# A change to a kernel

A Trainium2 kernel in Tile. Each change is traced through the code before it is run; then its result is given, and at the end why.

## The inputs

From the reference program:

~~~python
D_MODEL = 2048
BATCH = 1
SEQ = 256
DEPTH = 2
N_MIXERS = 4
ROPE_THETA = 500000.0
ROT_FRACTION = 4
NORM_EPS = 1e-6
NEG_INF = -1e30
Q_BLOCK = 128
MOBA_HEADS = D_MODEL // 128
MOBA_HEAD_DIM = 128
MOBA_BLOCK = 256
MOBA_TOPK = 3
MOBA_Q_CHUNK = 32
MLA_HEADS = D_MODEL // 128
MLA_Q_RANK = D_MODEL // 4
MLA_KV_RANK = D_MODEL // 4
MLA_NOPE_DIM = 128
MLA_ROPE_DIM = 64
MLA_V_DIM = 128
SWA_HEADS = D_MODEL // 64
SWA_KV_HEADS = SWA_HEADS // 8
SWA_HEAD_DIM = 64
SWA_WINDOW = 128
DIFF_HEADS = D_MODEL // 256
DIFF_HEAD_DIM = 128
D_FF = ((8 * D_MODEL // 3 + 255) // 256) * 256
CONV_WIDTH = 3
kernel_name = 'hybrid_moba_mla_swa_diff_convffn'
F32 = jnp.float32
~~~

The reference program's inputs, by name, type and shape:

~~~text
x: float32 [1, 256, 2048]
attn_norm: float32 [2, 2048]
ffn_norm: float32 [2, 2048]
moba_wq: float32 [1, 2048, 2048]
moba_wk: float32 [1, 2048, 2048]
moba_wv: float32 [1, 2048, 2048]
moba_gq: float32 [1, 128]
moba_gk: float32 [1, 128]
moba_wo: float32 [1, 2048, 2048]
mla_wq_a: float32 [1, 2048, 512]
mla_g_qa: float32 [1, 512]
mla_wq_b: float32 [1, 512, 3072]
mla_wkv_a: float32 [1, 2048, 576]
mla_g_kva: float32 [1, 512]
mla_wkv_b: float32 [1, 512, 4096]
mla_g_qn: float32 [1, 128]
mla_g_kn: float32 [1, 128]
mla_g_qr: float32 [1, 64]
mla_g_kr: float32 [1, 64]
mla_wo: float32 [1, 2048, 2048]
swa_wq: float32 [0, 2048, 2048]
swa_wk: float32 [0, 2048, 256]
swa_wv: float32 [0, 2048, 256]
swa_gq: float32 [0, 64]
swa_gk: float32 [0, 64]
swa_sinks: float32 [0, 32]
swa_wo: float32 [0, 2048, 2048]
diff_wq: float32 [0, 2048, 2048]
diff_wk: float32 [0, 2048, 2048]
diff_wv: float32 [0, 2048, 2048]
diff_gq: float32 [0, 128]
diff_gk: float32 [0, 128]
diff_lq1: float32 [0, 128]
diff_lk1: float32 [0, 128]
diff_lq2: float32 [0, 128]
diff_lk2: float32 [0, 128]
diff_g_sub: float32 [0, 256]
diff_wo: float32 [0, 2048, 2048]
ffn_w_gate: float32 [2, 2048, 5632]
ffn_w_up: float32 [2, 2048, 5632]
ffn_conv_w: float32 [2, 3, 5632]
ffn_conv_b: float32 [2, 5632]
ffn_w_down: float32 [2, 5632, 2048]
~~~

## The kernel

This version passes the check below. Parts that the changes do not touch are left out, as marked.

~~~python
import math
from contextlib import ExitStack
import numpy as np
import concourse.bass as bass
import concourse.tile as tile
from concourse import mybir
from concourse._compat import with_exitstack
F32 = mybir.dt.float32
F32R = mybir.dt.float32r
BF16 = mybir.dt.bfloat16
AF = mybir.ActivationFunctionType
ALU = mybir.AluOpType
PSUM = bass.MemoryType.PSUM
P = 128
S = 256
D = 2048
NT = S // P
KD = D // P
H = 16
DFF = 5632
NF = DFF // P
EPS = 1e-6
NEG = -1e30
MOBA_SCALE = 128 ** -0.5
MLA_SCALE = 192 ** -0.5
KVN = 288
C_AN, C_FN, C_GQA, C_GKVA, C_GQN, C_GKN, C_CW = 0, 32, 64, 68, 72, 73, 74
C_CB = C_CW + 6 * NF
C_END = C_CB + 2 * NF
T_MC, T_MS, T_LC, T_LS = 0, 64, 128, 256
T_END = 384
G_Q, G_K, G_QR, G_KR = 0, 128, 256, 320
G_END = 384
AHEAD_UNITS = 3
PAIRS = 3
AHEAD_PIECES = 4
BY_PIECE = 5
WO_OPEN, WO_OPEN2 = 4, 8
H_CUT = 12
def halves(o):
    return o.rearrange("p (t s) -> p t s", t=2)
def woven(o):
    return o.rearrange("p t s -> p s t")
def unwoven(o):
    return o.rearrange("p (s t) -> p t s", t=2)
MLA_WEIGHTS = {"k": "mla_wkn", "q": "mla_wqn", "v": "mla_wv", "r": "mla_wqr"}
MLA_ORDER = [
# ... lines 48 to 51 left out
    def __init__(self, tiles):
        self.tiles = tuple(tiles)
    def __getitem__(self, at):
        p, k, *rest = at
        return self.tiles[k >= H_CUT][(p, k - H_CUT * (k >= H_CUT), *rest)]
class Stream:
    def __init__(self, nc, raw_pool, part_pool, units, by_two):
        self.by_two = by_two
        self.nc, self.raw_pool, self.part_pool = nc, raw_pool, part_pool
        self.units = units
        self.pieces = [(u, i, n) for u, (_, k, n) in enumerate(units) for i in range(k)]
        self.raw, self.parts = {}, {}
        self.loaded = self.split_to = 0
    def load(self, upto):
        while self.loaded < min(upto, len(self.units)):
            u = self.loaded
            src, k, n = self.units[u]
            t = self.raw_pool.tile([P, 4 * 512], F32, name="raw")
            step = n if u < BY_PIECE else k * n
            for c in range(0, k * n, step):
                self.nc.sync.dma_start(t[:, c : c + step], src[:, c : c + step])
            self.raw[u] = t
            self.loaded += 1
    def begin(self, load_x):
        ends = (2, 2, 3, 4, 6, 6, 8, 8, 10, 10, 13, 16)
        load_x(0, 1)
        at = 1
        for u in range(AHEAD_UNITS):
            src, k, n = self.units[u]
            self.raw[u] = t = self.raw_pool.tile([P, 4 * 512], F32, name="raw")
# ... lines 82 to 89 left out
    def split(self, upto):
        while self.split_to < min(upto, len(self.pieces)):
            i = self.split_to
            u, j, n = self.pieces[i]
            self.load(u + AHEAD_UNITS)
            k = 2 if i % 2 == 0 and self.by_two(i) else 1
            if i % 2 == 0:
                self.pair = [
                    self.part_pool.tile([P, 2 * 512], F32R, name=name) for name in ("whi", "wlo")
# ... lines 99 to 113 left out
    def take(self, i):
        return self.parts.pop(i)
@with_exitstack
def trunk(ctx: ExitStack, tc: tile.TileContext, a, out):
    nc = tc.nc
    const = ctx.enter_context(tc.tile_pool(name="const", bufs=1))
    keep = ctx.enter_context(tc.tile_pool(name="keep", bufs=1))
    raw_pool = ctx.enter_context(tc.tile_pool(name="raw", bufs=AHEAD_UNITS))
    part_pool = ctx.enter_context(tc.tile_pool(name="parts", bufs=PAIRS))
    small = ctx.enter_context(tc.tile_pool(name="small", bufs=4))
    ps_acc = ctx.enter_context(tc.tile_pool(name="ps_acc", bufs=4, space=PSUM))
    ps_tp = ctx.enter_context(tc.tile_pool(name="ps_tp", bufs=2, space=PSUM))
    ps_sc = ctx.enter_context(tc.tile_pool(name="ps_sc", bufs=2, space=PSUM))
    ctx.enter_context(tc.manual_schedule())
    mm = nc.tensor.matmul
    def units_of(name, n=512):
        w = a[name]
        return [(w[u], w.shape[2] // n, n) for u in range(w.shape[0])]
    def grouped(name, per, g):
        return units_of(name)[g * per : (g + 1) * per]
# ... lines 134 to 141 left out
    units += units_of("mla_wq_a")
    for kind, g in MLA_ORDER:
        units += grouped(MLA_WEIGHTS[kind], 1, g)
    units += units_of("mla_wo")
    units += units_of("ffn_gu1")
    units += units_of("ffn_down1")
    assert len(units) == 370
    def by_two(i):
        return 24 <= i < 4 * 48 or 4 * 196 <= i < 4 * 222
    ws = Stream(nc, raw_pool, part_pool, units, by_two)
    att = ExitStack()
    att_pool = att.enter_context(tc.tile_pool(name="att", bufs=2))
    xT = keep.tile([P, KD, S], F32, name="xT")
    par = const.tile([P, C_END], F32, name="par")
    ones = const.tile([P, 1], F32, name="ones")
    nc.gpsimd.memset(ones, 1.0)
    zeros = const.tile([P, 256], BF16, name="zeros")
    nc.vector.memset(zeros, 0.0)
    idle = ps_sc.tile([P, 512], F32, name="sc")
    for _ in range(20):
        mm(idle[:, :S], zeros[:, :P], zeros, start=True, stop=True)
    warm = const.tile([P, 1], F32, name="warm")
# ... lines 164 to 166 left out
    tab = const.tile([P, T_END], F32, name="tab")
    gains = const.tile([P, G_END], F32, name="gains")
    head_gain = const.tile([P, 2], F32, name="head_gain")
    turned_tab = att_pool.tile([P, 2, 2 * NT, 32], F32, name="turned_tab", bufs=1)
    def load_gain(name, off):
        src = a[name]
        n = src.shape[1]
        nc.sync.dma_start(
            gains[:, off : off + n],
            bass.AP(tensor=src.tensor, offset=src.offset, ap=[[0, P], [1, n]]),
        )
    def load_moba():
        nc.sync.dma_start(tab[:, :T_LC], a["tab"][:, :T_LC])
        for i, (name, off) in enumerate((("moba_gq", G_Q), ("moba_gk", G_K))):
            load_gain(name, off)
            src = a[name]
            nc.sync.dma_start(
                head_gain[:, i : i + 1],
                bass.AP(tensor=src.tensor, offset=src.offset, ap=[[1, P], [1, 1]]),
            )
    def load_rest():
        nc.sync.dma_start(par[:, C_CW:], a["par"][:, C_CW:])
        nc.sync.dma_start(tab[:, T_LC:], a["tab"][:, T_LC:])
        load_gain("mla_g_qr", G_QR)
        load_gain("mla_g_kr", G_KR)
    def gained(dst, c, sn, rot, off):
        g = gains[:, off : off + rot]
        hf = rot // 2
        def over(s):
            return s[:, None, :].to_broadcast([P, NT, s.shape[1]])
        tc_ = tab[:, c : c + NT * rot].rearrange("p (t r) -> p t r", t=NT)
        ts_ = tab[:, sn : sn + NT * rot].rearrange("p (t r) -> p t r", t=NT)
        nc.vector.tensor_tensor(dst[:, :NT], tc_, over(g), op=ALU.mult)
        nc.vector.tensor_tensor(dst[:, NT:, :hf], ts_[:, :, :hf], over(g[:, hf:]), op=ALU.mult)
        nc.vector.tensor_tensor(dst[:, NT:, hf:], ts_[:, :, hf:], over(g[:, :hf]), op=ALU.mult)
    def moba_gains():
        nc.gpsimd.memset(head_gain[:32, :], 1.0)
        for i, off in enumerate((G_Q, G_K)):
            gained(turned_tab[:, i], T_MC, T_MS, 32, off)
    ident = const.tile([P, P], F32, name="ident")
# ... lines 207 to 211 left out
    mhalf = const.tile([P, 16], F32, name="mhalf")
    nc.gpsimd.memset(mhalf, -0.5)
    mask = const.tile([P, 2 * P], F32, name="mask")
# ... lines 215 to 219 left out
    def table_for(f):
        nc.scalar.activation(warm, ones, f)
    quanta = []
    side, ahead, release = {}, {}, {}
    def at(q, f, *args):
        side.setdefault(q, []).append((f, args))
    def freeing(q, f, *args):
        release.setdefault(q, []).append((f, args))
    def first(q, f, *args):
        ahead.setdefault(q, []).append((f, args))
    def add(f, *args):
        quanta.append((f, args))
        return len(quanta) - 1
    def tok_major(state, lhs, kt, k_last, t_hi, t_lo, n):
        if kt == 0:
            state["acc"] = [ps_acc.tile([P, 512], F32, name="acc") for _ in range(NT)]
        src = lhs()
        def product(t, part):
            w = halves(t_lo if part == 1 else t_hi)[:, :, : n // 2]
            mm(
                state["acc"][t][:, :n], src[:, kt, t, int(part == 2)], woven(w),
                start=kt == 0 and part == 0, stop=kt == k_last and part == 2,
            )
        if state.get("first") and kt == 0:
            order = [(t, part) for part in range(3) for t in range(NT)]
        else:
# ... lines 246 to 248 left out
    def open_bank(state):
        state["acc"] = ps_acc.tile([P, 512], F32, name="acc")
    def feat_major(state, rhs, k0, k_last, first, t_hi, t_lo, n, half=0):
        if first and half == 0 and "acc" not in state:
            open_bank(state)
        src = rhs()
        o = state["acc"][:, half * S : (half + 1) * S]
        for k in range(n // P):
            kt = k0 + k
            w_hi, w_lo = t_hi[:, k * P : (k + 1) * P], t_lo[:, k * P : (k + 1) * P]
            hi, lo = (woven(src[:, kt, :, part]) for part in range(2))
            mm(o, w_hi, hi, start=first and k == 0, stop=False, skip_group_check=True)
            mm(o, w_hi, lo, start=False, stop=False, skip_group_check=True)
            mm(o, w_lo, hi, start=False, stop=kt == k_last, skip_group_check=True)
    def feat_wide(state, rhs, k0, k_last, first, t_hi, t_lo, n):
# ... lines 264 to 267 left out
        for k in range(n // P):
            kt = k0 + k
            w_hi, w_lo = t_hi[:, k * P : (k + 1) * P], t_lo[:, k * P : (k + 1) * P]
            mm(
                o, w_hi, src[:, kt].rearrange("p t a s -> p (a s) t"),
                start=first and k == 0, stop=kt == k_last, skip_group_check=True,
            )
            mm(
# ... lines 276 to 278 left out
    class Norm:
        def __init__(self, gain_col, spread):
            self.gain_col, self.spread = gain_col, spread
            self.h, self.sq, self.kept = None, {}, None
        def high(self, j):
            if self.h is None:
                self.h = Tokens(
                    keep.tile([P, k * 2 * S], F32R, name=name)
                    .rearrange("p (k t a s) -> p k t a s", k=k, t=NT, a=2)
                    for k, name in ((H_CUT, "h"), (KD - H_CUT, "h_end"))
                )
            g = par[:, self.gain_col + j : self.gain_col + j + 1]
            nc.scalar.activation(self.h[:, j, :, 0], halves(xT[:, j, :]), AF.Copy, scale=g)
        def low(self, j):
            g = par[:, self.gain_col + j : self.gain_col + j + 1]
            hi, lo = self.h[:, j, :, 0], self.h[:, j, :, 1]
            nc.vector.scalar_tensor_tensor(
                lo, halves(xT[:, j, :]), g, hi.bitcast(F32), op0=ALU.mult, op1=ALU.subtract
            )
        def scaled(self, j):
            self.high(j)
            self.low(j)
        def square(self, j):
            if j == 0:
                self.acc = small.tile([P, S], F32, name="nacc", bufs=1)
                nc.scalar.activation(self.acc, xT[:, j, :], AF.Square)
            else:
                self.sq[j] = small.tile([P, S], F32, name="nsq", bufs=3)
                nc.scalar.activation(self.sq[j], xT[:, j, :], AF.Square)
        def total(self, j):
            if j:
                nc.vector.tensor_tensor(self.acc, self.acc, self.sq.pop(j), op=ALU.add)
        def squares4(self, i):
            t = att_pool.tile([P, 4, S], F32, name=f"sq4{min(i, 1)}", bufs=1)
            nc.scalar.activation(t, xT[:, 4 * i : 4 * i + 4, :], AF.Square)
            if i == 0:
                self.acc4 = t
            self.sq4 = t
        def total4(self, i):
            if i < 4:
                nc.vector.tensor_tensor(self.acc4, self.acc4, self.sq4, op=ALU.add)
                return
            self.acc = small.tile([P, S], F32, name="nacc", bufs=1)
            nc.vector.tensor_reduce(
                out=self.acc, in_=self.acc4.rearrange("p k s -> p s k"), op=ALU.add,
                axis=mybir.AxisListType.X,
            )
        def plan(self, q, j):
            at(q, self.high, j)
            at(q, self.square, j)
            at(q + 1, self.low, j)
            at(q + 1, self.total, j)
        def now(self, j):
            self.high(j)
            self.square(j)
            self.low(j)
            self.total(j)
        def sums(self):
            self.rstd = column_rstd(self.acc, 1.0 / D, self.kept)
        def rows(self):
            self.rstd_b = spread_rows(self.rstd) if self.spread else None
    def column_rstd(acc, inv_n, kept=None):
        st = ps_tp.tile([P, 512], F32, name="tp")
        for t in range(NT):
            mm(st[:, t : t + 1], acc[:, t * P : (t + 1) * P], ones, start=True, stop=True)
        ms = small.tile([P, NT], F32, name="ms")
        nc.vector.tensor_scalar(ms, st[:, :NT], inv_n, EPS, op0=ALU.mult, op1=ALU.add)
        r = small.tile([P, NT], F32, name="rstd")
        nc.gpsimd.tensor_tensor(r, ms, mhalf[:, :NT], op=ALU.pow)
        if kept is not None:
            for f, o in kept:
                nc.vector.tensor_scalar(o, ms, EPS / (f * f), None, op0=ALU.mult)
        return r
    def spread_rows(r):
        pb = ps_tp.tile([P, 512], F32, name="tp")
        for t in range(NT):
            nc.tensor.transpose(
                pb[:, t * P : (t + 1) * P], r[:, t : t + 1].to_broadcast([P, P]), ident
            )
        rb = small.tile([P, S], F32, name="rstd_b", bufs=1)
        nc.scalar.copy(rb, pb[:, :S])
        return rb
    def residual(state, j, half):
        x = halves(xT[:, j, :])
        for i in range(2) if half is None else (half,):
            acc = unwoven(state["acc"][:, i * S : (i + 1) * S])
            nc.vector.tensor_tensor(x, x, acc, op=ALU.add)
    def store(j):
        nc.sync.dma_start(out[:, j, :], xT[:, j, :])
    def last_tile(state):
        x = halves(xT[:, KD - 1, :])
        acc = unwoven(state["acc"][:, :S])
        o = halves(out[:, KD - 1, :])
        for t, queue in enumerate((nc.sync, nc.scalar)):
            nc.vector.tensor_tensor(x[:, t], x[:, t], acc[:, t], op=ALU.add)
            queue.dma_start(o[:, t], x[:, t])
    class Heads:
        early, last = 0, 1
        def __init__(self, state, n_heads, dh, tabs, scale, gain, factor=1.0, eps=None):
            self.eps = eps
            self.state, self.n, self.dh = state, n_heads, dh
            self.tabs, self.scale, self.gain, self.factor = tabs, scale, gain, factor
        def evac(self):
            n, dh = self.n, self.dh
            if dh == P:
                self.x = att_pool.tile([P, NT, n, dh], F32, name="qk", bufs=2)
# ... lines 385 to 394 left out
        def squares(self):
            self.sq = att_pool.tile([P, NT * self.n, self.dh], F32, name="sq", bufs=1)
            nc.scalar.activation(self.sq, self.x.rearrange("p t n d -> p (t n) d"), AF.Square)
        def squared(self):
            n = NT * self.n
            self.ms = small.tile([P, 16], F32, name="hms")[:, :n]
            nc.vector.tensor_reduce(
                out=self.ms, in_=self.sq, op=ALU.add, axis=mybir.AxisListType.X
            )
        def sums(self):
# ... lines 405 to 418 left out
            self.r = small.tile([P, 16], F32, name="hr" if self.dh == P else "rr")[:, :n]
            nc.gpsimd.tensor_tensor(self.r, self.ms, mhalf[:, :n], op=ALU.pow)
        def inverse(self):
            n = NT * self.n
            self.inv = small.tile([P, 16], F32, name="hinv", bufs=2)[:, :n]
            nc.vector.reciprocal(self.inv, self.r)
        def over(self, other, i0):
            r = self.r.rearrange("p (t n) -> p t n", t=NT)[:, :, i0 : i0 + other.n]
            o = other.inv.rearrange("p (t n) -> p t n", t=NT)
            nc.vector.tensor_tensor(r, r, o, op=ALU.mult)
            x = self.x[:, :, i0 : i0 + other.n]
            nc.vector.tensor_tensor(
                x, x, r[:, :, :, None].to_broadcast([P, NT, other.n, self.dh]), op=ALU.mult
            )
        def scaled(self):
            n = NT * self.n
            x = self.x.rearrange("p t n d -> p (t n) d")
            nc.vector.tensor_tensor(
                x, x, self.r[:, :, None].to_broadcast([P, n, self.dh]), op=ALU.mult
            )
        def rotate(self, stage):
# ... lines 440 to 443 left out
            x = self.x
            def over(s):
                return s[:, :, None, :].to_broadcast([P, NT, n, s.shape[2]])
            ct, st = tab_[:, :NT], tab_[:, NT:]
            if stage == 0:
                self.rot_parts = [
                    att_pool.tile([P, NT, n, rot], F32, name=name, bufs=1) for name in ("ro1", "ro2")
                ]
            t1, t2 = self.rot_parts
            def second(a, b):
                nc.vector.tensor_tensor(
                    t2[:, :, :, a], x[:, :, :, b], over(st[:, :, a]), op=ALU.mult
                )
            low, high = slice(0, hf), slice(hf, rot)
            if stage == 0:
                nc.vector.tensor_tensor(t1, x[:, :, :, :rot], over(ct), op=ALU.mult)
            if stage == self.early:
                second(low, high)
            if stage == 1:
                second(high, low)
            if stage == self.last:
                nc.vector.tensor_tensor(x[:, :, :, :rot], t1, t2, op=ALU.add)
        def turned(self, pair, i0):
            tp = ps_tp.tile([P, 512], F32, name="tp")
            flat = self.x.rearrange("p t n d -> p t (n d)")
            for i in range(2):
                for t in range(NT):
                    c = (i0 + i) * P
                    nc.tensor.transpose(
                        tp[:, (i * NT + t) * P : (i * NT + t + 1) * P], flat[:, t, c : c + P], ident
                    )
            pair["tp"] = tp
        def turned_out(self, dst, tp, i0):
            o = dst[:, i0 : i0 + 2, :].rearrange("p a s -> p (a s)")
            nc.scalar.activation(o, tp, AF.Copy, scale=self.gain())
    def three(o, w_hi, w_lo, m_hi, m_lo, start, stop):
        mm(o, w_hi, m_hi, start=start, stop=False)
        mm(o, w_hi, m_lo, start=False, stop=False)
        mm(o, w_lo, m_hi, start=False, stop=stop)
    class Head:
        def __init__(self, h, qT, kT, v, i, oT, scale, rope=None, parts=False):
            self.h, self.qT, self.kT, self.v, self.i = h, qT, kT, v, i
            self.oT, self.scale, self.rope, self.parts = oT, scale, rope, parts
        def factor(self):
            heads, i = self.scale
            return heads().r.rearrange("p (t n) -> p t n", t=NT)[:, :, i]
        def scores(self):
            sc = ps_sc.tile([P, 512], F32, name="sc")
            qT, kT, i = self.qT(), self.kT(), self.i
            if self.parts:
                (q0, q1), (k0, k) = qT, kT
                mm(sc[:, :P], q0[:, i], k0[:, i], start=True, stop=True)
                three(sc[:, P : 3 * P], q1[:, 0, i], q1[:, 1, i], k[:, 0, i], k[:, 1, i], True, True)
            else:
# ... lines 498 to 504 left out
        def biased(self):
            self.s = att_pool.tile([P, 3 * P], F32, name="s", bufs=3)
            self.st = small.tile([P, 8], F32, name="sst")
            for c, n, k in ((0, P, 0), (P, S, 1)):
                nc.vector.tensor_tensor_reduce(
                    out=self.s[:, c : c + n], in0=self.sc[:, c : c + n], in1=mask[:, 2 * P - n :],
                    scale=1.0, scalar=-3e38, op0=ALU.add, op1=ALU.max,
                    accum_out=self.st[:, k : k + 1],
                )
            nc.vector.scalar_tensor_tensor(
                self.st[:, 2:4], self.st[:, 0:2], -1.0, self.factor(), op0=ALU.mult, op1=ALU.mult
            )
        def exps(self):
            for c, n, k in ((0, P, 0), (P, S, 1)):
                nc.scalar.activation(
                    self.s[:, c : c + n], self.s[:, c : c + n], AF.Exp,
                    bias=self.st[:, 2 + k : 3 + k], scale=self.factor()[:, k : k + 1],
                    accum_out=self.st[:, 4 + k : 5 + k],
                )
        def normal(self):
            nc.vector.reciprocal(self.st[:, 6:8], self.st[:, 4:6])
            for c, n, k in ((0, P, 0), (P, S, 1)):
                nc.vector.tensor_scalar(
                    self.s[:, c : c + n], self.s[:, c : c + n], self.st[:, 6 + k : 7 + k], None,
                    op0=ALU.mult,
                )
        def turn(self):
            tp = ps_tp.tile([P, 512], F32, name="tp")
            for c in range(3):
                nc.tensor.transpose(tp[:, c * P : (c + 1) * P], self.s[:, c * P : (c + 1) * P], ident)
            self.tp = tp
        def turned(self):
            self.pT = att_pool.tile([P, 2, S], F32R, name="pT", bufs=2)
            self.pT1 = att_pool.tile([P, P], F32, name="pT1", bufs=2)
            hi, lo = self.pT[:, 0], self.pT[:, 1]
            nc.scalar.copy(hi, self.tp[:, :S])
            nc.scalar.copy(self.pT1, self.tp[:, S : 3 * P])
            nc.vector.tensor_tensor(lo, self.tp[:, :S], hi.bitcast(F32), op=ALU.subtract)
        def values(self):
            o = ps_sc.tile([P, 512], F32, name="sc")
            v = self.v()
            vs = slice(self.i * P, (self.i + 1) * P)
            v0, v1 = v
            three(o[:, :S], v0[:, 0, vs], v0[:, 1, vs], self.pT[:, 0], self.pT[:, 1], True, False)
            mm(o[:, P:S], v1[:, vs], self.pT1, start=False, stop=True)
            self.o = o
        def parted(self):
            oT = self.oT()
            hi, lo = oT[:, self.h, :, 0], oT[:, self.h, :, 1]
            o = halves(self.o[:, :S])
            nc.scalar.copy(hi, o)
            nc.vector.tensor_tensor(lo, o, hi.bitcast(F32), op=ALU.subtract)
        def plan(self, q, q_values):
            at(q, self.scores)
            freeing(q + 1, self.biased)
            at(q + 2, self.exps)
            at(q + 3, self.normal)
            at(q + 6, self.turn)
            freeing(q + 7, self.turned)
            at(q_values, self.values)
            freeing(q_values + 1, self.parted)
    n1 = Norm(C_AN, False)
    env = {}
    def moba_tiles(g):
        if g == 0:
            env["oT"] = att_pool.tile([P, H, NT, 2, P], F32R, name="oT", bufs=1)
        env["qT", g] = (
            att_pool.tile([P, 4, P], F32, name="q0", bufs=1),
            att_pool.tile([P, 2, 4, P], F32R, name="q1", bufs=1),
        )
        env["kT", g] = (
            att_pool.tile([P, 4, P], F32, name="k0", bufs=1),
            att_pool.tile([P, 2, 4, S], F32R, name="k", bufs=1),
        )
        env["v", g] = (
            att_pool.tile([P, 2, 512], F32R, name="v"), att_pool.tile([P, 512], F32, name="v1"),
        )
    def whole(o, src, gain):
        if gain is None:
            nc.scalar.copy(o, src)
        else:
            nc.scalar.activation(o, src, AF.Copy, scale=gain)
    def low_part(hi, lo, src, gain):
        if gain is None:
            nc.vector.tensor_tensor(lo, src, hi.bitcast(F32), op=ALU.subtract)
        else:
            nc.vector.scalar_tensor_tensor(
                lo, src, gain, hi.bitcast(F32), op0=ALU.mult, op1=ALU.subtract
            )
    def in_parts(hi, lo, src, gain):
        whole(hi, src, gain)
        low_part(hi, lo, src, gain)
    def queries_out(dst, tp, i0, gain):
        q0, q1 = dst
        src = tp.rearrange("p (a t s) -> p a t s", a=2, t=NT)
        hi, lo = q1[:, 0, i0 : i0 + 2], q1[:, 1, i0 : i0 + 2]
        whole(hi, src[:, :, 1], gain)
        whole(q0[:, i0 : i0 + 2], src[:, :, 0], gain)
        low_part(hi, lo, src[:, :, 1], gain)
    def keys_out(dst, tp, i0, gain):
        k0, k = dst
        src = tp.rearrange("p (a s) -> p a s", a=2)
        hi, lo = k[:, 0, i0 : i0 + 2], k[:, 1, i0 : i0 + 2]
        whole(hi, src, gain)
        whole(k0[:, i0 : i0 + 2], src[:, :, :P], gain)
        low_part(hi, lo, src, gain)
    def evac_parts(state, key, scale):
        v0, v1 = env[key]
        hi, lo = halves(v0[:, 0]), halves(v0[:, 1])
        first_, second = (unwoven(state["acc"][t][:, :512]) for t in range(NT))
        r = [scale()[:, t : t + 1] for t in range(NT)] if scale else [None] * NT
        whole(hi, first_, r[0])
        low_part(hi, lo, first_, r[0])
        whole(halves(v1), second, r[1])
    def plan_turns(q, hs, out):
        for i0 in (0, 2):
            pair = {}
            at(q + i0 // 2, hs.turned, pair, i0)
            freeing(q + i0 // 2 + 1, lambda p=pair, i0=i0: out(p["tp"], i0))
    at(-1, n1.scaled, 0)
    eps_qk = const.tile([P, 2, NT], F32, name="eps_qk")
# ... lines 626 to 629 left out
    for g in range(4):
        for kind in "qkv":
            state = {"first": g == 0 and kind == "q"}
            for kt in range(KD):
                q = add(tok_major, state, lambda: n1.h, kt, KD - 1)
                if g == 0 and kind == "q" and kt + 1 < KD:
                    first(q + 1, n1.scaled, kt + 1)
            if g == 0 and kind == "q":
                for i in range(4):
                    at(q + 5 + 3 * i, n1.squares4, i)
                for i in range(1, 5):
                    at(q + 7 + 3 * i, n1.total4, i)
                at(q + 25, n1.sums)
            if kind == "q":
                at(q, moba_tiles, g)
            if kind == "v":
                at(q, evac_parts, state, ("v", g), lambda: n1.rstd)
                q_v = q
                continue
            w = "qk".index(kind)
            hs = Heads(
                state, 4, P, lambda w=w: turned_tab[:, w], None,
                lambda w=w: head_gain[:, w : w + 1], 1.0 if w else MOBA_SCALE, eps_qk[:, w],
            )
            env[kind, g] = hs
            at(q, hs.evac)
            at(q + 1, hs.squares)
            if w:
                d = 0 if g else 9
                at(q + 2, hs.squared)
                at(q + d + 2, hs.sums)
                at(q + d + 5, hs.scaled)
                at(q + d + 5, hs.rotate, 0)
                at(q + d + 6, hs.rotate, 1)
                plan_turns(q + d + 9, hs, lambda tp, i0, g=g, hs=hs: keys_out(env["kT", g], tp, i0, hs.gain()))
                q_k = q + d + 11
            else:
                at(q + 2, hs.squared)
                at(q + (27 if g == 0 else 3), hs.sums)
                d = 0 if g else 2
                at(q + d + 4, hs.rotate, 0)
                at(q + d + 5, hs.rotate, 1)
                plan_turns(q + d + 8, hs, lambda tp, i0, g=g, hs=hs: queries_out(env["qT", g], tp, i0, hs.gain()))
        for i in range(4):
# ... lines 674 to 676 left out
            )
            q0 = q_k + 1 + (2 * i if g == 3 else 3 * i)
            hd.plan(q0, max(q0 + (8 if g == 3 else 9), q_v + 2 + i))
    def plan_wo(norm, order, narrow):
        states = {}
        seen = set()
        done = {}
        ready = []
        last = None
        for j, kq in order:
            wide = j >= narrow
            pr = j if wide else j // 2 - KD
            states.setdefault(pr, {})
            fresh = pr not in seen
            seen.add(pr)
            def work(t_hi, t_lo, n, j=j, kq=kq, pr=pr, fresh=fresh):
                if fresh:
                    open_bank(states[pr])
                feat_major(states[pr], lambda: env["oT"], 4 * kq, KD - 1, fresh, t_hi, t_lo, n, j % 2)
            def work_wide(t_hi, t_lo, n, kq=kq, pr=pr, fresh=fresh):
                feat_wide(states[pr], lambda: env["oT"], 4 * kq, KD - 1, fresh, t_hi, t_lo, n)
            last = add(work_wide if wide else work)
            done[j] = done.get(j, 0) + 1
            if wide:
                if done[j] == 4:
                    at(last, residual, states[pr], j, None)
                    ready.append((last, j))
            elif done[j] == 4 and done.get(j ^ 1, 0) == 4:
                for jj in (j & ~1, j | 1):
                    at(last, residual, states[pr], jj, jj % 2)
                    ready.append((last, jj))
        nxt = 0.0
        for i, (q, jj) in enumerate(ready):
            nxt = max(nxt, q + 1)
            if i < KD - 1:
                norm.plan(int(nxt), jj)
                nxt += 2.5
            else:
                at(int(nxt) - 1, norm.now, jj)
        at(last - 16, table_for, AF.Silu)
        at(last + 3, norm.sums)
        at(last + 4, norm.rows)
        return last
    n2 = Norm(C_FN, True)
    plan_wo(n2, WO_ORDER, 0)
    ffn = {}
    def open_ffn(layer):
        if layer == 0:
            att.close()
        else:
            att2.close()
        ffn["stack"] = ExitStack()
        ffn["pool"] = ffn["stack"].enter_context(tc.tile_pool(name=f"ffn{layer}", bufs=2))
        ffn["a"] = ffn["pool"].tile([P, NF, NT, 2, P], F32R, name="a", bufs=1)
        ffn["g"] = [ffn["pool"].tile([P, S + 2], F32, name=f"g{i}", bufs=1) for i in range(2)]
        for g in ffn["g"]:
            nc.vector.memset(g[:, 0:2], 0.0)
    class FTile:
        def __init__(self, layer, j, norm):
            self.layer, self.j, self.norm = layer, j, norm
            self.gate, self.up = {}, {}
        def cw(self, i):
            c = C_CW + (self.layer * 3 + i) * NF + self.j
            return par[:, c : c + 1]
        def rest(self, state):
            state["lo"] = ffn["pool"].tile([P, S], F32, name="lo")
            nc.scalar.copy(state["lo"], state["acc"][:, S:])
        def total(self, state):
            nc.vector.tensor_tensor(state["lo"], state["lo"], state["acc"][:, :S], op=ALU.add)
            return unwoven(state["lo"])
        def evac_gate(self):
            self.g = ffn["g"][self.j % 2]
            nc.vector.tensor_tensor(
                halves(self.g[:, 2:]), self.total(self.gate), halves(self.norm.rstd_b), op=ALU.mult
            )
        def conv_last(self):
            self.c = ffn["pool"].tile([P, S], F32, name="c")
            cb = C_CB + self.layer * NF + self.j
            nc.scalar.activation(
                self.c, self.g[:, 2:], AF.Identity, bias=par[:, cb : cb + 1], scale=self.cw(2)
            )
        def conv_rest(self):
            for i in (1, 0):
                nc.vector.scalar_tensor_tensor(
                    self.c, self.g[:, i : i + S], self.cw(i), self.c, op0=ALU.mult, op1=ALU.add
                )
        def silu(self):
            nc.scalar.activation(self.c, self.c, AF.Silu)
        def scaled(self):
            nc.vector.tensor_tensor(self.c, self.c, self.norm.rstd_b, op=ALU.mult)
        def product(self):
            c = halves(self.c)
            nc.vector.tensor_tensor(c, c, self.total(self.up), op=ALU.mult)
        def high(self):
            nc.scalar.copy(ffn["a"][:, self.j, :, 0], halves(self.c))
        def low(self):
            hi, lo = ffn["a"][:, self.j, :, 0], ffn["a"][:, self.j, :, 1]
            nc.vector.tensor_tensor(lo, halves(self.c), hi.bitcast(F32), op=ALU.subtract)
    def plan_gate_up(layer, norm):
        for j in range(NF):
            f = FTile(layer, j, norm)
            for kind, st in (("g", f.gate), ("u", f.up)):
                for kq in range(4):
                    q = add(lambda t_hi, t_lo, n, st=st, kq=kq: feat_wide(
                        st, lambda: norm.h, 4 * kq, KD - 1, kq == 0, t_hi, t_lo, n))
                if kind == "g":
                    if j == 0:
                        at(q, open_ffn, layer)
# ... lines 785 to 797 left out
    def plan_down_feat(norm):
        for j in range(KD):
            st, last = {}, NF // 4 - 1
            if norm is None and j == KD - 1:
                rest = {}
                for kq in range(last):
                    q = add(lambda t_hi, t_lo, n, st=st, kq=kq: feat_wide(
                        st, lambda: ffn["a"], 4 * kq, 4 * last - 1, kq == 0, t_hi, t_lo, n))
                at(q, residual, st, j, None)
                q = add(lambda t_hi, t_lo, n, st=rest: feat_major(
                    st, lambda: ffn["a"], 4 * last, NF - 1, True, t_hi, t_lo, n))
                at(q, last_tile, rest)
                continue
            for kq in range(last + 1):
                q = add(lambda t_hi, t_lo, n, st=st, kq=kq: feat_wide(
                    st, lambda: ffn["a"], 4 * kq, NF - 1, kq == 0, t_hi, t_lo, n))
            at(q, residual, st, j, None)
            if norm is None:
                at(q, store, j)
            elif j < KD - 1:
                norm.plan(q + 2, j)
            else:
                at(q, norm.now, j)
                at(q + 12, norm.sums)
        return q
    plan_down_feat(n3)
    att2 = ExitStack()
    q_start = len(quanta)
    def open_mla():
        nonlocal att_pool
        ffn["stack"].close()
        att_pool = att2.enter_context(tc.tile_pool(name="att2", bufs=2))
        env["ckv"] = att_pool.tile([P, NT, 2 * KVN], F32, name="ckv", tag="ro2", bufs=1)
        env["ckvT"] = att_pool.tile([P, 4, NT, 2, P], F32R, name="ckvT", bufs=1)
        env["cqT"] = att_pool.tile([P, 4, NT, 2, P], F32R, name="cqT", bufs=1)
        env["oT"] = att_pool.tile([P, H, NT, 2, P], F32R, name="oT", bufs=1)
        env["qr0"] = att_pool.tile([P, 8, P], F32, name="qr0", bufs=1)
        env["qr1"] = att_pool.tile([P, H, P], F32R, name="qr1", bufs=1)
        env["kr0"] = att_pool.tile([P, 2, P], F32, name="kr0", bufs=1)
        env["kr"] = att_pool.tile([P, 3, S], F32R, name="kr", bufs=1)
    def kva_evac(state, half):
        for t in range(NT):
            nc.scalar.activation(
                halves(env["ckv"][:, t, half * KVN : (half + 1) * KVN]),
                unwoven(state["acc"][t][:, :KVN]),
                AF.Copy, scale=n3.rstd[:, t : t + 1],
            )
    def kva_stats():
        ss = small.tile([P, NT, 2], F32, name="kvss")
        for t in range(NT):
            for k, (lo, hi) in enumerate(((0, 512), (512, 576))):
                junk = att_pool.tile([P, 512], F32, name="kvjunk", tag="sq", bufs=1)
                nc.vector.tensor_tensor_reduce(
                    out=junk[:, : hi - lo], in0=env["ckv"][:, t, lo:hi], in1=env["ckv"][:, t, lo:hi],
                    scale=1.0 / (hi - lo), scalar=0.0, op0=ALU.mult, op1=ALU.add,
                    accum_out=ss[:, t, k : k + 1],
                )
        ms = small.tile([P, NT * 2], F32, name="kvms")
        nc.vector.tensor_scalar(ms, ss.rearrange("p t k -> p (t k)"), EPS, None, op0=ALU.add)
        env["kvr"] = small.tile([P, NT * 2], F32, name="kvr")
        nc.gpsimd.tensor_tensor(env["kvr"], ms, mhalf[:, : NT * 2], op=ALU.pow)
    def kva_scale():
        r = env["kvr"]
        for t in range(NT):
            c = env["ckv"][:, t]
            nc.vector.tensor_scalar(c[:, :512], c[:, :512], r[:, 2 * t : 2 * t + 1], None, op0=ALU.mult)
            nc.vector.scalar_tensor_tensor(
                c[:, 512:], c[:, 512:], r[:, 2 * t + 1 : 2 * t + 2], gains[:, G_KR : G_KR + 64],
                op0=ALU.mult, op1=ALU.mult,
            )
    def kva_rotate():
        env["krr"] = att_pool.tile([P, NT, 2, 64], F32, name="krr", bufs=1)
        for t in range(NT):
            x = env["ckv"][:, t, 512:]
            ct = tab[:, T_LC + t * 64 : T_LC + (t + 1) * 64]
            st = tab[:, T_LS + t * 64 : T_LS + (t + 1) * 64]
            t1 = att_pool.tile([P, 64], F32, name="kro1", bufs=2)
            t2 = att_pool.tile([P, 64], F32, name="kro2", bufs=2)
            nc.vector.tensor_tensor(t1, x, ct, op=ALU.mult)
            nc.vector.tensor_tensor(t2[:, :32], x[:, 32:], st[:, :32], op=ALU.mult)
            nc.vector.tensor_tensor(t2[:, 32:], x[:, :32], st[:, 32:], op=ALU.mult)
            for i in range(2):
                nc.vector.tensor_tensor(env["krr"][:, t, i], t1, t2, op=ALU.add)
    def kva_turn(r):
        tp = ps_tp.tile([P, 512], F32, name="tp")
        for t in range(NT):
            nc.tensor.transpose(
                tp[:, t * P : (t + 1) * P], env["ckv"][:, t, r * P : (r + 1) * P], ident
            )
        env["ckv_tp", r] = tp
    def kva_turned(r):
        hi, lo = env["ckvT"][:, r, :, 0], env["ckvT"][:, r, :, 1]
        g = par[:, C_GKVA + r : C_GKVA + r + 1]
        in_parts(hi, lo, halves(env["ckv_tp", r][:, :S]), g)
    def kr_turn():
        tp = env["kr_tp"] = ps_tp.tile([P, 512], F32, name="tp")
        for t in range(NT):
            nc.tensor.transpose(
                tp[:, t * P : (t + 1) * P], env["krr"][:, t].rearrange("p i d -> p (i d)"), ident
            )
    def kr_turned():
        tp = env["kr_tp"]
        kr, kr0 = env["kr"], env["kr0"]
        nc.vector.tensor_copy(kr[:, 0], tp[:, :S])
        for i in range(2):
            rows = slice(i * 64, (i + 1) * 64)
            nc.vector.tensor_tensor(
                kr[rows, 1 + i], tp[rows, :S], kr[rows, 0].bitcast(F32), op=ALU.subtract
            )
            nc.vector.tensor_copy(kr0[rows, i], tp[rows, :P])
    def rotary_out(tp, i0):
        src = tp.rearrange("p (a t s) -> p a t s", a=2, t=NT)
        q1 = env["qr1"].rearrange("p (j b) s -> p j b s", b=2)[:, i0 : i0 + 2]
        rows = slice(0, 64), slice(64, P)
        for b in range(2):
            nc.scalar.copy(q1[rows[b], :, b], src[rows[b], :, 1])
        nc.scalar.copy(env["qr0"][:, i0 : i0 + 2], src[:, :, 0])
        for b in range(2):
            nc.vector.tensor_tensor(
                q1[rows[1 - b], :, b], src[rows[b], :, 1], q1[rows[b], :, b].bitcast(F32),
                op=ALU.subtract,
            )
    cq = {}
    def cq_part(state, r):
        g = par[:, C_GQA + r : C_GQA + r + 1]
        src = unwoven(state["acc"][:, :S])
        hi, lo = env["cqT"][:, r, :, 0], env["cqT"][:, r, :, 1]
        nc.scalar.activation(hi, src, AF.Copy, scale=g)
        if r == 0:
            sq = cq["acc"] = att_pool.tile([P, S], F32, name="cacc", bufs=1)
        else:
            sq = small.tile([P, S], F32, name="nsq", bufs=3)
        nc.scalar.activation(halves(sq), src, AF.Square)
        nc.vector.scalar_tensor_tensor(lo, src, g, hi.bitcast(F32), op0=ALU.mult, op1=ALU.subtract)
        if r:
            nc.vector.tensor_tensor(cq["acc"], cq["acc"], sq, op=ALU.add)
    def cq_sums():
        st = ps_tp.tile([P, 512], F32, name="tp")
        for t in range(NT):
            mm(st[:, t : t + 1], cq["acc"][:, t * P : (t + 1) * P], ones, start=True, stop=True)
        ms = small.tile([P, NT], F32, name="cms")
        r = n3.rstd
        nc.vector.tensor_scalar(ms, st[:, :NT], 1.0 / 512, None, op0=ALU.mult)
        nc.vector.tensor_tensor(ms, ms, r, op=ALU.mult)
        nc.vector.tensor_tensor(ms, ms, r, op=ALU.mult)
        nc.vector.tensor_scalar(ms, ms, EPS, None, op0=ALU.add)
        f = small.tile([P, NT], F32, name="cf")
        nc.gpsimd.tensor_tensor(f, ms, mhalf[:, :NT], op=ALU.pow)
        cq["scale"] = small.tile([P, NT], F32, name="cscale", bufs=1)
        nc.vector.tensor_tensor(cq["scale"], f, r, op=ALU.mult)
    def gained_tables():
        env["gtab"] = att_pool.tile([P, 2 * NT, 64], F32, name="gtab", bufs=1)
        gained(env["gtab"], T_LC, T_LS, 64, G_QR)
        for i in range(2):
            rest = slice((1 - i) * 64, (2 - i) * 64)
            nc.gpsimd.memset(env["kr0"][:, i], 0.0)
            nc.vector.tensor_copy(env["kr"][rest, 1 + i], zeros[rest, :S])
    for part in range(2):
        state = {}
        for kt in range(KD):
            q = add(tok_major, state, lambda: n3.h, kt, KD - 1)
            if part == kt == 0:
                at(q, open_mla)
            if part == 0 and kt == 8:
                at(q, gained_tables)
            if part == 0 and kt == 12:
                at(q, table_for, AF.Exp)
        at(q, kva_evac, state, part)
    at(q + 1, kva_stats)
    at(q + 4, kva_scale)
    at(q + 5, kva_rotate)
    for r in range(4):
        at(q + 7 + 2 * r, kva_turn, r)
        at(q + 8 + 2 * r, kva_turned, r)
    at(q + 15, kr_turn)
    at(q + 16, kr_turned)
    for r in range(4):
        state = {}
        for kq in range(4):
            q = add(lambda t_hi, t_lo, n, st=state, kq=kq: feat_major(
                st, lambda: n3.h, 4 * kq, KD - 1, kq == 0, t_hi, t_lo, n))
        at(q, cq_part, state, r)
    at(q + 4, cq_sums)
    def open_room():
        t = keep.tile([P, H_CUT * 2 * S], F32, name="room", tag="h")
        env["room"] = t.rearrange("p (k s) -> p k s", k=24)
        t = keep.tile([P, (KD - H_CUT) * 2 * S], F32R, name="vparts", tag="h_end")
        env["parts"] = t.rearrange("p (k s) -> p k s", k=8)
    at(q, open_room)
    def mla_tiles(g):
        i = 4 * (g % 2)
        env["qT", g] = env["room"][:, i : 4 + i]
        env["kT", g] = env["room"][:, 8 + i : 12 + i]
        i = 4 * (g % 2)
        env["v", g] = (
            env["parts"][:, i : 4 + i].rearrange("p (a c) s -> p a (c s)", a=2),
            env["room"][:, 16 + i // 2 : 18 + i // 2].rearrange("p c s -> p (c s)"),
        )
    def column(c):
        return lambda: par[:, c : c + 1]
    for kind, g in MLA_ORDER:
        state = {}
        for kt in range(4):
            q = add(tok_major, state, lambda kind=kind: env["ckvT" if kind in "kv" else "cqT"], kt, 3)
        if kind == "k":
            at(q, mla_tiles, g)
        if kind == "v":
            at(q, evac_parts, state, ("v", g), None)
            continue
        if kind == "r":
            hs = Heads(state, 8, 64, lambda: env["gtab"], lambda: cq["scale"], None, MLA_SCALE)
            env["r", g] = hs
            at(q + 1, hs.evac)
            at(q + 1, hs.squares)
            at(q + 2, hs.squared)
            at(q + 2, hs.sums)
            hs.early, hs.last = 1, 2
            for stage in range(3):
                at(q + 2 + stage, hs.rotate, stage)
            continue
        hs = Heads(state, 4, P, None, None if kind == "k" else lambda: cq["scale"],
                   column(C_GKN if kind == "k" else C_GQN), 1.0 if kind == "k" else MLA_SCALE)
        at(q + 1, hs.evac)
        at(q + 1, hs.squares)
        at(q + 2, hs.squared)
        at(q + 2, hs.sums)
        if kind == "q":
            env["lq", g] = hs
            at(q + 5, hs.inverse)
            at(q + 6, lambda hs=hs, g=g: env["r", g // 2].over(hs, g % 2 * 4))
            pair = {}
            at(q + 8, lambda p=pair, g=g: env["r", g // 2].turned(p, g % 2 * 2))
            freeing(q + 9, lambda p=pair, g=g: rotary_out(p["tp"], 2 * g))
        else:
            at(q + 5, hs.scaled)
        plan_turns(
            q + (5 if kind == "q" else 7), hs,
            lambda tp, i0, g=g, hs=hs, kind=kind: hs.turned_out(env[kind + "T", g], tp, i0),
        )
        if kind == "q":
            for i in range(4):
                h = 4 * g + i
                hd = Head(
                    h, lambda g=g: env["qT", g], lambda g=g: env["kT", g], lambda g=g: env["v", g],
                    i, lambda: env["oT"], (lambda g=g: env["lq", g], i),
                    rope=lambda h=h: (
                        env["qr0"][:, h // 2], env["qr1"][:, h],
                        env["kr0"][:, h % 2], (env["kr"][:, 0], env["kr"][:, 1 + h % 2]),
                    ),
                )
                q0 = q + 11 + (2 if g == 3 else 3) * i
                hd.plan(q0, q0 + 9)
    n4 = Norm(C_FN + KD, True)
    plan_wo(n4, WO_ORDER2, WO_OPEN2)
    plan_gate_up(1, n4)
    plan_down_feat(None)
    assert len(quanta) == len(ws.pieces), (len(quanta), len(ws.pieces))
    ws.split(1)
    for f, args in side.pop(-1):
        f(*args)
    for q, (f, args) in enumerate(quanta):
        for g, gargs in ahead.pop(q, []):
            g(*gargs)
        upto = q + min(1 + q // 6, AHEAD_PIECES) + (1 + q) % 2 * by_two(q)
        ws.split(upto if q < 4 * 196 else upto - AHEAD_PIECES + 1)
        f(*args, *ws.take(q))
        for g, gargs in release.pop(q, []):
            g(*gargs)
        ws.split(upto)
        for g, gargs in side.pop(q, []):
            g(*gargs)
    assert not release
    for q in sorted(side):
        for g, gargs in side[q]:
            g(*gargs)
    ffn["stack"].close()
def wo_order(opened):
    order = []
    for lo, hi in ((0, opened), *((j, j + 2) for j in range(opened, KD, 2))):
        if hi - lo > 2:
            for kqs in ((0, 1), (2,), (3,)):
                order += [(j, kq) for j in range(lo, hi) for kq in kqs]
        else:
            order += [(j, kq) for j in range(lo, hi) for kq in range(4)]
    return order
WO_ORDER, WO_ORDER2 = wo_order(WO_OPEN), wo_order(WO_OPEN2)
def _units(pieces, per=4):
    n = pieces.shape[0]
    return np.ascontiguousarray(
        pieces.reshape(n // per, per, P, -1).transpose(0, 2, 1, 3).reshape(n // per, P, -1)
    )
def _by_token(w, n=512):
    k, m = w.shape
    return _units(w.reshape(k // P, P, m // n, n).transpose(2, 0, 1, 3).reshape(-1, P, n))
def _feature_pieces(w):
    k, m = w.shape
    return w.reshape(k // 512, 4, P, m // P, P).transpose(3, 0, 2, 1, 4).reshape(m // P, k // 512, P, 512)
def _by_feature(w, order=None):
    p = _feature_pieces(w)
    if order is not None:
        p = np.stack([p[j, kq] for j, kq in order])
    return _units(p.reshape(-1, P, 512))
def _columns(v):
    return v.reshape(-1, P).T
def _rotary(rot):
    half = rot // 2
    inv = np.float32(500000.0) ** (-np.arange(half, dtype=np.float32) / np.float32(half))
    ang = np.arange(S, dtype=np.float32)[:, None] * inv.astype(np.float32)[None, :]
    c, s = np.cos(ang).astype(np.float32), np.sin(ang).astype(np.float32)
    cc = np.concatenate([c, c], 1).reshape(NT, P, rot).transpose(1, 0, 2).reshape(P, NT * rot)
    ss = np.concatenate([-s, s], 1).reshape(NT, P, rot).transpose(1, 0, 2).reshape(P, NT * rot)
    return cc, ss
def _layout(i):
    f = {k: np.asarray(v) for k, v in i.items()}
    o = {"xT": f["x"].reshape(S, KD, P).transpose(2, 1, 0)}
    for n in ("moba_wq", "moba_wk", "moba_wv"):
        o[n] = _by_token(f[n][0])
    o["moba_wo"] = _by_feature(f["moba_wo"][0], WO_ORDER)
    o["mla_wo"] = _by_feature(f["mla_wo"][0], WO_ORDER2)
    for layer in range(2):
        g, u = _feature_pieces(f["ffn_w_gate"][layer]), _feature_pieces(f["ffn_w_up"][layer])
        o[f"ffn_gu{layer}"] = _units(np.stack([g, u], 1).reshape(-1, P, 512))
    for layer in range(2):
        o[f"ffn_down{layer}"] = _by_feature(f["ffn_w_down"][layer])
    o["mla_wkv_a"] = _by_token(f["mla_wkv_a"][0], KVN)
    o["mla_wq_a"] = _by_feature(f["mla_wq_a"][0])
    wqb = f["mla_wq_b"][0].reshape(512, H, 192)
    o["mla_wqn"] = _by_token(np.ascontiguousarray(wqb[:, :, :128]).reshape(512, -1))
    o["mla_wqr"] = _by_token(np.ascontiguousarray(wqb[:, :, 128:]).reshape(512, -1))
    wkvb = f["mla_wkv_b"][0].reshape(512, H, 256)
    o["mla_wkn"] = _by_token(np.ascontiguousarray(wkvb[:, :, :128]).reshape(512, -1))
    o["mla_wv"] = _by_token(np.ascontiguousarray(wkvb[:, :, 128:]).reshape(512, -1))
    for n in ("moba_gq", "moba_gk", "mla_g_qr", "mla_g_kr"):
        o[n] = f[n]
    o["par"] = np.ascontiguousarray(np.concatenate(
        [_columns(f["attn_norm"].reshape(-1)), _columns(f["ffn_norm"].reshape(-1)),
         _columns(f["mla_g_qa"][0]), _columns(f["mla_g_kva"][0]),
         _columns(f["mla_g_qn"][0]), _columns(f["mla_g_kn"][0]),
         _columns(f["ffn_conv_w"].reshape(-1)), _columns(f["ffn_conv_b"].reshape(-1))], 1))
    mc, ms = _rotary(32)
    lc, ls = _rotary(64)
    o["tab"] = np.ascontiguousarray(np.concatenate([mc, ms, lc, ls], 1).astype(np.float32))
    return o
def kernel(**inputs):
    import concourse.bacc as bacc
    from concourse.bass_utils import run_bass_kernel_spmd
    nc = bacc.Bacc("TRN2", target_bir_lowering=False, num_devices=1)
    arrays, aps = {}, {}
    for name, v in _layout(inputs).items():
        v = np.ascontiguousarray(v)
        arrays[f"in_{name}"] = v
        aps[name] = nc.dram_tensor(
            f"in_{name}", v.shape, mybir.dt.from_np(v.dtype), kind="ExternalInput"
        ).ap()
    out = nc.dram_tensor("out_0", (P, KD, S), F32, kind="ExternalOutput").ap()
    with tile.TileContext(nc) as tc:
        trunk(tc, aps, out)
    r = run_bass_kernel_spmd(nc, [arrays], core_ids=[0])
    return np.ascontiguousarray(r.results[0]["out_0"].transpose(2, 1, 0)).reshape(1, S, D)
~~~

## The check

Each version is built for the chip and then run in the instruction-level simulator with its race detector on. The run must end, and the outputs must be finite and agree with the reference within bounds. A version can fail by a data race, a semaphore race, a deadlock, NaN or inf, wrong values, a read of memory that it has not written, or a refusal by the build. The simulator fills memory that was never written with NaN and refuses most reads of bytes that still belong to an earlier tile. Tile gives a tile its slot at its first write; tiles of one tag take their slots in the order in which the code first writes them, while other ready work may be reordered; a deadlock over slots is found when the kernel is built.

## Change 1, to the kernel above

~~~diff
--- before.py
+++ after.py
@@ -1002,29 +1002,31 @@
         if kind == "k":
             at(q, mla_tiles, g)
         if kind == "v":
-            at(q, evac_parts, state, ("v", g), None)
+            at(q + (2 if g == 3 else 0), evac_parts, state, ("v", g), None)
             continue
         if kind == "r":
             hs = Heads(state, 8, 64, lambda: env["gtab"], lambda: cq["scale"], None, MLA_SCALE)
             env["r", g] = hs
             at(q + 1, hs.evac)
             at(q + 1, hs.squares)
+            hs.early, hs.last = 1, 2
+            at(q + 2, hs.rotate, 0)
             at(q + 2, hs.squared)
             at(q + 2, hs.sums)
-            hs.early, hs.last = 1, 2
-            for stage in range(3):
-                at(q + 2 + stage, hs.rotate, stage)
+            at(q + 3, hs.rotate, 1)
+            at(q + 4, hs.rotate, 2)
             continue
         hs = Heads(state, 4, P, None, None if kind == "k" else lambda: cq["scale"],
                    column(C_GKN if kind == "k" else C_GQN), 1.0 if kind == "k" else MLA_SCALE)
-        at(q + 1, hs.evac)
-        at(q + 1, hs.squares)
-        at(q + 2, hs.squared)
-        at(q + 2, hs.sums)
+        e = q + (2 if kind == "q" and g > 1 else 1)
+        at(e, hs.evac)
+        at(e, hs.squares)
+        at(e + 1, hs.squared)
+        at(e + 1, hs.sums)
         if kind == "q":
             env["lq", g] = hs
-            at(q + 5, hs.inverse)
-            at(q + 6, lambda hs=hs, g=g: env["r", g // 2].over(hs, g % 2 * 4))
+            at(e + 4, hs.inverse)
+            at(e + 5, lambda hs=hs, g=g: env["r", g // 2].over(hs, g % 2 * 4))
             pair = {}
             at(q + 8, lambda p=pair, g=g: env["r", g // 2].turned(p, g % 2 * 2))
             freeing(q + 9, lambda p=pair, g=g: rotary_out(p["tp"], 2 * g))
@@ -1045,7 +1047,7 @@
                         env["kr0"][:, h % 2], (env["kr"][:, 0], env["kr"][:, 1 + h % 2]),
                     ),
                 )
-                q0 = q + 11 + (2 if g == 3 else 3) * i
+                q0 = q + (15 if g == 1 else 11) + (2 if g == 3 else 3) * i
                 hd.plan(q0, q0 + 9)
     n4 = Norm(C_FN + KD, True)
     plan_wo(n4, WO_ORDER2, WO_OPEN2)
@@ -1075,7 +1077,7 @@
     order = []
     for lo, hi in ((0, opened), *((j, j + 2) for j in range(opened, KD, 2))):
         if hi - lo > 2:
-            for kqs in ((0, 1), (2,), (3,)):
+            for kqs in ((0, 1), (2,), (3,)) if opened == WO_OPEN else ((0,), (1,), (2,), (3,)):
                 order += [(j, kq) for j in range(lo, hi) for kq in kqs]
         else:
             order += [(j, kq) for j in range(lo, hi) for kq in range(4)]
~~~

### Trace

1. The hunks, in the diff's order.
 - (a) `evac_parts` for `v`, g=3 moves from q to q+2. It touches two `ps_acc` banks and the `parts`/`room` slices used for odd g.
 - (b) For `r`, `rotate` stage 0 moves ahead of `squared` and `sums` in quantum q+2. Stages 1 and 2 stay at q+3 and q+4. It touches `ro1` and `ro2`.
 - (c) For `q` with g>1, evac, squares, squared, sums, inverse and over all move one quantum later. It touches `qk`, `sq`, `hms`, `hr`, `hinv`.
 - (d) Heads of g=1 start at q+15 instead of q+11. It touches `ps_sc`, `ps_tp`, `s`, `sst`, `pT`, and reads of `qT`, `kT`, `v`, `hr`.
 - (e) `wo_order` for `opened` = 8 walks kq one at a time. It touches `ps_acc` banks, `oT` reads and the layout of `mla_wo`.

2. The entries of `MLA_ORDER` are left out, and the distances between groups depend on them. The code shows 4 `k`, 4 `q`, 4 `v` and 2 `r` groups of four quanta each. An order that fits the printed delays is k0 r0 q0 v0 k1 q1 v1 r1 k2 q2 v2 k3 q3 v3. It is used below as a working assumption, with times counted from the end q of q1: v1=4, r1=8, k2=12, q2=16, v2=20, k3=24, q3=28, v3=32.

3. Hunk (d) against shared memory. `i = 4 * (g % 2)` makes g=3 reuse the q, k and v slices of g=1. These are slices of long-lived tiles, so an early g=3 write would not be refused; it would give wrong values. Does any g=3 write come before the last g=1 read?
 - Scores of g=1 now run at 15, 18, 21, 24. `turned_out` for k3 is `freeing(q + 7 + 1)`, which is 32 and 33. For q3 it is 34 and 35. Both are later than 24.
 - Values are at q0+9: 24, 27, 30, 33. The old v3 evacuation at 32 would have come before the last of these; with hunk (a) it is emitted at 34, after 33. The margin is one quantum, and the dependency tracker then holds the write behind the read. Hunks (a) and (d) belong together.

4. Hunk (a), PSUM side. v3's two `acc` banks are read at v3+2. With `bufs=4` and two banks per token-major group, a group's banks are needed again by the second group after it, at q+5. If `plan_wo` follows v3, pairs 0 and 1 take q3's banks at 33 and 35, and q3 was evacuated at 30. Pair 2 takes v3's first bank at 37 and pair 3 the second at 39; v3 was evacuated at 34. No cycle. Values of g=3 start at 28+11+9=48, after 34.

5. Hunk (b). Stage 0 writes only `t1 = x * ct`, since `self.early` is 1 before any stage runs. It reads x from `evac` at q+1 and the table from `gained_tables`. The printed rotate lines never use `self.r` or `self.ms`. The middles of `rotate` and `sums` are left out, but their printed ends show `sums` producing `self.r` from `self.ms`. `ro2` shares its tag with `ckv`, whose last use, `kva_turn` at q+13, precedes the sixteen `mla_wq_a` quanta. Swapping independent Vector work leaves the data alone.

6. Hunk (c). Is everything ready for its consumer? For q2: evac and squares 18, squared and sums 19, inverse 22, over 23. `turned` of the rope heads is at q+8 = 24, after over. `plan_turns(q + 5)` reads x at 21, after evac at 18. The accumulator is read at q+2, before reuse at q+5. `sq` has one slot: written at q+2, read at q+3, and the next group's squares come no earlier than q+5. `qk` has two slots: k2's x is last transposed at 20 and q2's at 22, while k3's evac allocates at 25 and q3's at 30.

7. `hr` has four slots, and the r of q1 must last until the final `exps` of g=1 at 24+2=26. Allocations run: q1 at 2, k2 at 14, q2 at 19, k3 at 26, q3 at 31. At the earliest the fourth allocation after q1's can need its slot, at 31, which is later than 26. The longer lifetime fits.

8. Hunk (d), pools.
 - g=0 heads start at -1, 2, 5, 8; g=1 at 15, 18, 21, 24; g=2 at 27, 30, 33, 36. The three-quantum spacing continues from g=1 into g=2.
 - `ps_sc`: at 27 the values of g=1 head 1 and the scores of g=2 head 0 take two banks. Both of the banks opened at 24 were drained in `release` at 25. At 17 a values bank opens after the scores bank of 15 is drained at 16. Two suffice.
 - `ps_tp`: head turns fall at 21, 24, 27, 30. q2's turns are at 21 and 22, its rope turn at 24, k3's at 31 and 32. Quanta 21 and 24 hold two tiles, none holds three, and each is drained by `freeing` one quantum later, before that quantum's side work.
 - `s` (3 slots) lives from q0+1 to q0+6 and its slot returns after nine quanta. `pT` (2 slots) lives from q0+7 to q0+9 and its slot returns at q0+13.

9. Hunk (e), `oT` reads. The new order is kq=0 for j 0..7, then 1, 2, 3, starting at positions 0, 8, 16, 24: quanta 33, 41, 49, 57. `parted` of the last head is at 18 for g=0, 34 for g=1, 46 for g=2 and 55 for g=3. Each precedes its reader. Under the old order kq=1 was read at 34 before that quantum's `release`, so the reorder is what makes the delayed g=1 safe.

10. Hunk (e), accumulation. Pairs open at positions 0, 2, 4, 6, always at an even j, where `fresh` gives `start=True`. The odd j then accumulates with `start=False` in the other half of the bank. The Trainium skill's PSUM page says the first matmul clears the bank's bits in the quadrants it writes, and an unset bit makes a later write overwrite. Only the pair's first matmul starts, before any work for its odd half, so no partial sum is lost. kq=3 remains last for every j, so `done`, `residual` and the final `stop` stay at the same positions. Wide pairs begin at position 32, after pair 0's residuals at 25.

11. Weight layout. `_by_feature(f["mla_wo"][0], WO_ORDER2)` packs from the same list that `plan_wo` walks, so pieces match consumers. `WO_ORDER` is called with `opened == WO_OPEN` and is unchanged. The order still has 64 entries, so the 370-unit and piece-count asserts hold.

12. Weighing. No fault follows from the printed lines. The riskiest access is the v3 write onto v1's slices beside the delayed g=1 value products. The line `at(q + (2 if g == 3 else 0), evac_parts, ...)` puts the write one quantum behind the last read under the assumed order. The residual risk is an `MLA_ORDER` with a different spacing, where wrong values would be the likely result. The forecast is a pass.

Verdict before the run: it passes the check (chance of passing: 88 in 100).

### Result

The version passed the check. It also gave the right result on a Trainium2 chip.

## Why change 1 passed

A near version read memory that it had not written, or went out of bounds:

~~~text
RuntimeError: Attempt to read data for sbuf tensor oT_10615 (id: 1332) accessed memory that's potentially conflicting with
  - a_3645 (line 730, id: 518)
~~~

From that version to this one:

~~~diff
--- before.py
+++ after.py
@@ -1078,5 +1078,5 @@
     for lo, hi in ((0, opened), *((j, j + 2) for j in range(opened, KD, 2))):
         if hi - lo > 2:
-            for kqs in ((0, 1), (2,), (3,)):
+            for kqs in ((0, 1), (2,), (3,)) if opened == WO_OPEN else ((0,), (1,), (2,), (3,)):
                 order += [(j, kq) for j in range(lo, hi) for kq in kqs]
         else:
~~~

The deciding place is the output projection's read of `oT` after the g=1 heads moved from q+11 to q+15. If `MLA_ORDER` (left out) runs k1 q1 v1 r1 k2 q2 v2 k3 q3 v3, then, counted from the end of q1, the last g=1 head starts at 24, takes its values at 33, and `parted` writes its `oT` rows in the release of 34. `plan_wo` begins at 33.

With `((0, 1), (2,), (3,))` the second piece, j=0 with kq=1, runs at 34 and reads heads 4 to 7. The driver calls `f(*args, *ws.take(q))` before the release list, so head 7 is read before its write is issued.

The near version fails there: its `oT` read meets bytes of `a`, a tile of the feed-forward pool closed before `oT` was made. The message names the tiles, not the head; head 7 is the likely one.

`((0,), (1,), (2,), (3,))` puts kq=1 at position 8, quantum 41, seven after the write. The rule is in the code: every reader of a head's rows of `oT` must be emitted after that head's `parted`, since dependencies are traced from emitted instructions. In the first kernel q+11 protected the old order: that head was written at 30. The chip gave the right result for this version; no chip run of the near one is shown.

The trace in hindsight. The forecast was right. Step 9 decided it: it computed `parted` at 34 for g=1, the old kq=1 read at 34 ahead of the release, and the new read at 41. That is the clash the near version's message shows.

Step 5 is false where it says `kva_turn` at q+13 "precedes the sixteen `mla_wq_a` quanta": those are q+1 to q+16, so q+13 lies among them. The use still ends before the first `MLA_ORDER` quantum, q+17, so `ro2` is safe.

The quanta counted from the end of q1 in steps 3, 4 and 6 to 9 rest on the order guessed in step 2, and step 5 on partly hidden `rotate` and `sums`. The pass settles the doubt of step 12 about spacing; the near message agrees with the guessed order.

To carry over. When a change delays the producers of a buffer in a hand-ordered schedule, recount the quantum of the last write against the first consumer that reads it, including whether that quantum's matmuls are emitted before its release list. Check whether a reordering of the consumer in the same change is what restores the gap.
